# A change to a kernel

A Trainium2 kernel in raw Bass for eight cores. Each change is traced through the code before it is run; then its result is given, and at the end why.

## The inputs

From the reference program:

~~~python
D_MODEL = 1024
BATCH = 8
SEQ = 2048
DEPTH = 1
CTX_LEN = 256
GRID_W = 64
CHUNK = 64
EPS = 1e-6
RET_HEADS = 4
RET_DK = 256
RET_DV = 512
RET_QK = RET_HEADS * RET_DK
RET_V = RET_HEADS * RET_DV
ROPE_THETA = 10000.0
ROPE_FREQS = RET_DK // 4
SSD_INNER = 2 * D_MODEL
SSD_HEADDIM = 64
SSD_HEADS = SSD_INNER // SSD_HEADDIM
SSD_GROUPS = 8
SSD_HPG = SSD_HEADS // SSD_GROUPS
SSD_STATE = 128
SSD_BC = SSD_GROUPS * SSD_STATE
SSD_CONV_W = 5
SSD_CONV_DIM = SSD_INNER + 2 * SSD_BC
SSD_NORM_GROUP = SSD_INNER // SSD_GROUPS
N_BRANCH = 2
IN_SIZES = (RET_QK, RET_QK, RET_V, RET_V, SSD_INNER, SSD_CONV_DIM, 2 * SSD_HEADS, N_BRANCH * D_MODEL)
IN_OFFSETS = tuple(int(o) for o in np.cumsum(IN_SIZES)[:-1])
IN_DIM = int(sum(IN_SIZES))
def setup_inputs(seed: int = 0) -> dict:
    key = jax.random.key(seed)
    ks = jax.random.split(key, 20)
    nrm = lambda k, shape, scale: jax.random.normal(k, shape, jnp.float32) * scale
    x = nrm(ks[0], (BATCH, SEQ, D_MODEL), 1.0)
    c = nrm(ks[1], (BATCH, D_MODEL), 1.0)
    ctx = nrm(ks[2], (BATCH, CTX_LEN, D_MODEL), 1.0)
    c_ctx = nrm(ks[3], (D_MODEL,), 1.0)
    w_mod = nrm(ks[4], (DEPTH, D_MODEL, 3 * D_MODEL), 0.5 * D_MODEL ** -0.5)
    b_mod = nrm(ks[5], (DEPTH, 3 * D_MODEL), 0.02)
    norm_pre_w = 1.0 + nrm(ks[6], (DEPTH, D_MODEL), 0.02)
    norm_post_w = 1.0 + nrm(ks[7], (DEPTH, D_MODEL), 0.02)
    w_in = nrm(ks[8], (DEPTH, D_MODEL, IN_DIM), D_MODEL ** -0.5)
    gamma0 = 1.0 - 2.0 ** (-5.0 - np.arange(RET_HEADS))
    ret_decay = (jnp.asarray(np.log(gamma0 / (1.0 - gamma0)), jnp.float32)[None, None, :]
                 + nrm(ks[9], (DEPTH, 2, RET_HEADS), 0.1))
    ret_gn_w = 1.0 + nrm(ks[10], (DEPTH, RET_V), 0.02)
    ssd_conv_w = nrm(ks[11], (DEPTH, SSD_CONV_W, SSD_CONV_DIM), SSD_CONV_W ** -0.5)
    ssd_conv_b = nrm(ks[12], (DEPTH, SSD_CONV_DIM), 0.02)
    dt0 = jnp.exp(jax.random.uniform(ks[13], (DEPTH, 2, SSD_HEADS), jnp.float32,
                                     float(np.log(1e-3)), float(np.log(1e-1))))
    ssd_dt_bias = dt0 + jnp.log(-jnp.expm1(-dt0))
    ssd_a_log = jnp.log(jax.random.uniform(ks[14], (DEPTH, 2, SSD_HEADS), jnp.float32, 1.0, 16.0))
    ssd_D = 1.0 + nrm(ks[15], (DEPTH, SSD_HEADS), 0.1)
    ssd_norm_w = 1.0 + nrm(ks[16], (DEPTH, SSD_INNER), 0.02)
    w_ret_o = nrm(ks[17], (DEPTH, RET_V, D_MODEL), RET_V ** -0.5)
    w_ssd_o = nrm(ks[18], (DEPTH, SSD_INNER, D_MODEL), SSD_INNER ** -0.5)
    w_out = nrm(ks[19], (DEPTH, D_MODEL, D_MODEL), D_MODEL ** -0.5)
    return {'x': x, 'c': c, 'ctx': ctx, 'c_ctx': c_ctx, 'w_mod': w_mod, 'b_mod': b_mod,
            'norm_pre_w': norm_pre_w, 'norm_post_w': norm_post_w, 'w_in': w_in,
            'ret_decay': ret_decay, 'ret_gn_w': ret_gn_w, 'ssd_conv_w': ssd_conv_w,
            'ssd_conv_b': ssd_conv_b, 'ssd_dt_bias': ssd_dt_bias, 'ssd_a_log': ssd_a_log,
            'ssd_D': ssd_D, 'ssd_norm_w': ssd_norm_w, 'w_ret_o': w_ret_o, 'w_ssd_o': w_ssd_o,
            'w_out': w_out}
~~~

## The kernel

This version passes the check below. Parts that the changes do not touch are left out, as marked.

~~~python
import numpy as np
import ml_dtypes
from contextlib import ExitStack
import concourse.bass as bass
import concourse.mybir as mybir
from concourse.bass_utils import run_bass_kernel_spmd
F32 = mybir.dt.float32
BF16 = mybir.dt.bfloat16
AF = mybir.ActivationFunctionType
ALU = mybir.AluOpType
EPS = 1e-6
NTOK = 2304
NCTX = 256
NLAT = 2048
V_NPW, V_BMOD, V_CONVW, V_CONVB, V_GNW, V_SNW, V_D, V_DTB, V_AL, NV = 0, 8, 32, 192, 224, 240, 256, 272, 273, 274
R_NPOST, R_BG, R_D, R_DTB, R_ALOG, R_RDEC, NR = 0, 1024, 2048, 2080, 2144, 2208, 2216
RS = 2048
def order(keys):
    return {k: i + 1 for i, k in enumerate(keys)}
def build_program():
    nc = bass.Bass("TRN2", target_bir_lowering=False)
    def din(name, shape, dt=F32):
        return nc.dram_tensor(name, list(shape), dt, kind="ExternalInput").ap()
    x_d = din("x", [NLAT, 1024])
# ... lines 25 to 43 left out
    yrT_d = nc.dram_tensor("yrT_scr", [2048, NLAT], BF16, kind="Internal").ap()
# ... lines 45 to 48 left out
    ysT_d = nc.dram_tensor("ysT_scr", [2048, NLAT], BF16, kind="Internal").ap()
    w_in_v = w_in_d.rearrange("(kc p) n -> p kc n", p=128)
    w_mod_v = w_mod_d.rearrange("(kc p) n -> p kc n", p=128)
    w_out_v = w_out_d.rearrange("(kc p) n -> p kc n", p=128)
    w_o_v = [w_ret_o_d.rearrange("(kc p) n -> p kc n", p=128), w_ssd_o_d.rearrange("(kc p) n -> p kc n", p=128)]
    with ExitStack() as st:
        def sb(name, shape, dt, stack=st):
            return stack.enter_context(nc.sbuf_tensor(name, list(shape), dt))
        def sem(name):
            return st.enter_context(nc.semaphore(name))
        ps_all = st.enter_context(nc.psum_tensor("ps_all", [128, 4096], F32))
        def bank(i, n=1):
            return ps_all[:, i * 512:(i + n) * 512]
        hT = sb("hT", [128, 8, NTOK], BF16)
        vecs = sb("vecs_s", [128, NV], F32)
# ... lines 64 to 74 left out
        with ExitStack() as ph:
# ... lines 76 to 107 left out
            def sync_0(e):
                for dst, src in ((vecs, vecs_d), (identb, identb_d), (swapb, swapb_d), (ropec, ropec_d)):
                    e.dma_start(out=dst[:], in_=src[:, :]).then_inc(s_const, 16)
# ... lines 111 to 117 left out
                for t in range(18):
                    if t >= 3:
                        e.wait_ge(s_xb, t - 2)
                    src = ctx_d[t * 128:(t + 1) * 128, :] if t < 2 else x_d[(t - 2) * 128:(t - 1) * 128, :]
                    e.dma_start(out=xt0[t % 3][:], in_=src).then_inc(s_xt[t % 3], 16)
# ... lines 123 to 138 left out
            def vector_0(e):
# ... lines 140 to 145 left out
                e.tensor_tensor(out=modv[:], in0=ps_mod.rearrange("p (a b) -> p a b", b=2),
                                in1=vecs[:, V_BMOD:V_BMOD + 24].unsqueeze(2).broadcast_to([128, 24, 2]), op=ALU.add).then_inc(s_modv, 1)
                e.wait_ge(s_modv, 1)
                e.scalar_tensor_tensor(out=sc1[:], in0=modv[:, 8:16, :], scalar=1.0,
                                       in1=vecs[:, V_NPW:V_NPW + 8].unsqueeze(2).broadcast_to([128, 8, 2]),
                                       op0=ALU.add, op1=ALU.mult).then_inc(s_modv, 1)
                e.tensor_copy(out=shf[:], in_=modv[:, 0:8, :]).then_inc(s_modv, 1)
                e.tensor_tensor(out=Gt0[:], in0=ps_gate, in1=rowsb[:, 1024:2048], op=ALU.add).then_inc(s_gt, 1)
                e.wait_ge(s_gt, 1)
                e.tensor_tensor(out=Gt0[:], in0=Gt0[:], in1=rowsb[:, 0:1024], op=ALU.mult).then_inc(s_gt, 1)
                e.wait_ge(s_modv, 3)
                for t in range(18):
# ... lines 158 to 163 left out
                    e.tensor_scalar(out=xb0[t % 2][:], in0=xt0[t % 3][:], scalar1=rs0[:, t:t + 1], scalar2=None, op0=ALU.mult).then_inc(s_xb, 1)
# ... lines 165 to 200 left out
        s_yst = [sem("s_yst%d" % i) for i in range(2)]
        with ExitStack() as ph:
            wst = [sb("wstR%d" % i, [128, 8, 256], F32, ph) for i in range(2)]
            wbf = [sb("wbfR%d" % i, [128, 8, 256], BF16, ph) for i in range(3)]
            KT = sb("KT", [128, 2, NTOK], BF16, ph)
            QT = sb("QT", [128, 2, NLAT], BF16, ph)
# ... lines 207 to 238 left out
            s_wst = [sem("s_wstR%d" % i) for i in range(2)]
# ... lines 240 to 303 left out
            def sync_R(e):
                def load(h, u):
                    n = N_UNIT[h, u] - 1
                    if n >= 2:
                        e.wait_ge(s_cast, n - 1)
                    c0 = unit_col(h, u)
                    e.dma_start(out=wst[n % 2][:], in_=w_in_v[:, :, c0:c0 + 256]).then_inc(s_wst[n % 2], 16)
# ... lines 311 to 313 left out
                for h in range(4):
# ... lines 315 to 319 left out
                    for c in range(8):
                        n = 8 * h + c
                        e.wait_ge(s_yc, n + 1)
                        dst = yrT_d[h * 512:(h + 1) * 512, 256 * c:256 * c + 256].rearrange("(fc p) t -> p fc t", p=128)
                        e.dma_start(out=dst, in_=yT[n % 2][:]).then_inc(s_yst[n % 2], 16)
                for i in range(2):
                    e.wait_ge(s_yst[i], 16 * 16)
                end_phase(e, 2)
            def scalar_R(e):
# ... lines 329 to 341 left out
                def cast(h, u):
                    n = N_UNIT[h, u] - 1
                    e.wait_ge(s_wst[n % 2], 16 * (n // 2 + 1))
                    if n >= 3:
                        e.wait_ge(s_psp, UNIT_END[n - 3])
                    e.activation(out=wbf[n % 3][:], in_=wst[n % 2][:], func=AF.Copy).then_inc(s_cast, 1)
                def state_copy(h, d, j):
                    n = 16 * h + 8 * d + j
                    e.wait_ge(s_up, n + 1)
                    if d == 0:
                        dst = Sb[:, 7 - j, :]
                    else:
                        dst = Sf[j % 2][:]
                        if 8 * h + j >= 2:
                            e.wait_ge(s_y, 2 * (8 * h + j - 1))
                    e.activation(out=dst, in_=S32[d][:], func=AF.Copy).then_inc(s_scp, 1)
                def key_evac(h, j):
# ... lines 359 to 361 left out
                    for p in range(2):
                        ins = e.activation(out=Ktm[0][:, t0 + p:t0 + n:2, :], in_=pst[:, 0:n * 256].rearrange("p (t i) -> p t i", i=256)[:, p:n:2, :],
                                           func=AF.Copy, scale=t_kd[0][p])
                    ins.then_inc(s_kf, 1)
                def evac(h, u, done):
                    if unit_of(u) not in done:
                        done.add(unit_of(u))
                        cast(h, unit_of(u))
                    bk = PSP[USES.index(u) % 5]
                    e.wait_ge(s_psp, N_PSP[(h,) + u])
                    if u[0] == "s1" and u[3] < 0:
                        e.activation(out=KT[:, u[2], 0:256], in_=bank(bk)[:, 0:256], func=AF.Copy).then_inc(s_pa, 1)
                    elif u[0] == "s1":
# ... lines 375 to 377 left out
                        e.activation(out=xsb[n % 3][:], in_=bank(bk), func=AF.Copy, scale=1.0 if u[1] == "k" else 1.0 / 16.0).then_inc(s_pa, 1)
                    elif u[0] == "v":
                        e.activation(out=Vt[:, u[2], u[1] * 256:(u[1] + 1) * 256], in_=bank(bk)[:, 0:256], func=AF.Copy).then_inc(s_pa, 1)
# ... lines 381 to 383 left out
                for h in range(4):
# ... lines 385 to 390 left out
                    for m in MIX:
                        if m == "g":
                            evac(h, next(gs), done)
                        elif m[0] == "t":
# ... lines 395 to 397 left out
                    for c in range(10):
# ... lines 399 to 413 left out
                        if c >= 2:
                            n = 8 * h + c - 2
                            e.wait_ge(s_trR, n + 1)
                            if n >= 2:
                                e.wait_ge(s_yst[n % 2], 16 * (n // 2))
                            e.activation(out=yT[n % 2][:].rearrange("p f (q i) -> p q f i", q=2),
                                         in_=pst[:, 0:1024].rearrange("p (q f i) -> p q f i", q=2, f=4), func=AF.Copy).then_inc(s_yc, 1)
                end_phase(e, 2)
            def vector_R(e):
                def update(h, d, j):
# ... lines 424 to 434 left out
                    else:
                        e.scalar_tensor_tensor(out=S32[d][:], in0=S32[d][:], scalar=t_g[d], in1=psd, op0=ALU.mult, op1=ALU.add).then_inc(s_up, 1)
                def key_evac(h, j):
                    e.wait_ge(s_kf, 5 * h + j + 1)
                    t0, n = KGRP[j]
                    for p in range(2):
                        ins = e.tensor_scalar(out=Ktm[1][:, t0 + p:t0 + n:2, :], in0=pst[:, 0:n * 256].rearrange("p (t i) -> p t i", i=256)[:, p:n:2, :],
                                              scalar1=t_kd[1][p], scalar2=None, op0=ALU.mult)
                    ins.then_inc(s_kb, 1)
                for h in range(4):
                    e.wait_ge(s_t1a, h + 1)
                    e.scalar_tensor_tensor(out=tab[:, 0:512], in0=rtab[:, 0:512], scalar=nlg[:, h:h + 1], in1=tab[:, 0:512],
                                           op0=ALU.mult, op1=ALU.max).then_inc(s_tmx, 1)
                    for i, u in enumerate(KQ):
                        if u[0] == "s1" and u[3] < 0:
                            continue
# ... lines 451 to 454 left out
                        if u[0] == "s1":
# ... lines 456 to 458 left out
                            e.scalar_tensor_tensor(out=v3(rt[2 * (n % 2)][:]), in0=v3(bank(bk)), scalar=1.0 if kind == "k" else 1.0 / 16.0,
                                                   in1=cosb[dc][:, crow, :], op0=ALU.mult, op1=ALU.mult).then_inc(s_pd, 1)
                        else:
                            e.wait_ge(s_psp, N_PSP[(h,) + u])
                            e.tensor_tensor(out=v3(rt[2 * (n % 2) + 1][:]), in0=v3(bank(bk)), in1=sinb[dc][:, crow, :], op=ALU.mult).then_inc(s_pd, 1)
                    e.wait_ge(s_tab, h + 1)
                    for m in MIX:
                        if m[0] == "t":
                            key_evac(h, int(m[1]))
                        elif m[0] == "s":
                            update(h, 0, int(m[1]))
                    e.wait_ge(s_rope, 16 * (h + 1))
                    for c in range(9):
                        if c < 8:
# ... lines 473 to 477 left out
                            e.tensor_tensor(out=M[n % 2][:], in0=bank(6).rearrange("p (k i) -> p k i", k=2), in1=t_mask, op=ALU.mult).then_inc(s_mask, 1)
                            e.tensor_tensor(out=Qf[n % 2][:], in0=QT[:, :, 256 * c:256 * c + 256], in1=t_row[0].unsqueeze(1).broadcast_to([128, 2, 256]),
                                            op=ALU.mult).then_inc(s_qf, 1)
                        if c >= 1:
# ... lines 482 to 494 left out
                            for qt in range(2):
                                sl = 2 * (n % 2) + qt
                                e.wait_ge(s_rc, 2 * n + qt + 1)
                                e.scalar_tensor_tensor(out=nmr[:, sl:sl + 1], in0=mv[:, sl, 0:1], scalar=-1.0, in1=rstd[:, sl:sl + 1],
                                                       op0=ALU.mult, op1=ALU.mult).then_inc(s_nm, 1)
                end_phase(e, 2)
            def tensor_R(e):
                def project(h, u, done):
# ... lines 503 to 510 left out
                    elif h >= 1:
# ... lines 512 to 520 left out
                    if unit_of(u) not in done:
                        done.add(unit_of(u))
                        e.wait_ge(s_cast, un + 1)
                    for kc in range(8):
                        if u[0] == "s1":
                            t0, n = (0, 256) if u[3] < 0 else (256 + u[3] * 512, 512)
                            ins = e.matmul(bank(bk)[:, 0:n], lhsT=wv[:, kc, u[2] * 128:(u[2] + 1) * 128], rhs=hT[:, kc, t0:t0 + n],
                                           start=(kc == 0), stop=(kc == 7))
                        else:
                            ins = e.matmul(bank(bk)[:, 0:256], lhsT=hT[:, kc, u[2] * 128:(u[2] + 1) * 128], rhs=wv[:, kc, :],
                                           start=(kc == 0), stop=(kc == 7))
# ... lines 532 to 566 left out
                for h in range(4):
# ... lines 568 to 571 left out
                    for m in MIX:
                        if m == "g":
                            project(h, next(gs), done)
                        elif m[0] == "t":
# ... lines 576 to 615 left out
            def gpsimd_R(e):
                for h in range(4):
                    for x in ROT:
# ... lines 619 to 621 left out
                        dst = KT[:, dc, 256 + qb * 512:256 + (qb + 1) * 512] if kind == "k" else QT[:, dc, qb * 512:(qb + 1) * 512]
                        e.tensor_tensor(out=dst, in0=rt[2 * (n % 2)][:], in1=rt[2 * (n % 2) + 1][:], op=ALU.add).then_inc(s_rope, 1)
                    e.wait_ge(s_rope, 16 * (h + 1))
                    e.wait_ge(s_tab, h + 1)
                    for c in range(9):
                        if c < 8:
# ... lines 628 to 630 left out
                            e.tensor_tensor(out=Qb[n % 2][:], in0=QT[:, :, 256 * c:256 * c + 256], in1=t_row[1].unsqueeze(1).broadcast_to([128, 2, 256]),
                                            op=ALU.mult).then_inc(s_qb, 1)
                        if c >= 1:
                            n = 8 * h + c - 1
                            for qt in range(2):
                                e.wait_ge(s_yn, 2 * n + qt + 1)
                                if n >= 2:
                                    e.wait_ge(s_trR, n - 1)
                                e.tensor_tensor(out=yg[2 * (n % 2) + qt][:], in0=yn[qt][:], in1=Gs[:, 2 * (c - 1) + qt, :], op=ALU.mult).then_inc(s_yg, 1)
                end_phase(e, 2)
            sync_R(nc.sync)
            scalar_R(nc.scalar)
# ... lines 643 to 650 stand in the diff
            identf = sb("identf_s", [64, 64], F32, ph)
            msk = sb("msk", [64, NTOK], F32, ph)
            dt = sb("dt", [64, NTOK], F32, ph)
            av = sb("av", [64, NTOK], F32, ph)
            cum = sb("cum", [64, NTOK], F32, ph)
            nl = sb("nl", [64, NTOK], F32, ph)
            wt = sb("wt", [64, NTOK], F32, ph)
            rest = [sb("rest%d" % i, [64, NTOK], F32, ph) for i in range(2)]
            hi = [[sb("hi%d_%d" % (i, k), [64, NTOK], BF16, ph) for k in range(3)] for i in range(2)]
            ec = sb("ec", [64, NLAT], BF16, ph)
            tot = sb("tot", [64, 17], F32, ph)
            ets = sb("ets", [64, 16], F32, ph)
# ... lines 663 to 692 left out
            def sync_D(e):
                e.dma_start(out=wdtf[:], in_=w_in_v[:, :, 12288:12352]).then_inc(s_wdt, 16)
# ... lines 695 to 699 left out
                e.dma_start(out=etp[:], in_=et_d.rearrange("a s -> (a s)").unsqueeze(0).partition_broadcast(128)).then_inc(s_etp, 16)
# ... lines 701 to 709 left out
            def scalar_D(e):
                e.activation(out=aexp[:], in_=vecs[0:64, V_AL:V_AL + 1], func=AF.Exp).then_inc(s_aexp, 1)
                e.wait_ge(s_wdt, 16)
                e.activation(out=wdt[:], in_=wdtf[:], func=AF.Copy).then_inc(s_wdtc, 1)
                for b in range(5):
                    t0, n = (0, 256) if b == 0 else (256 + (b - 1) * 512, 512)
                    e.wait_ge(s_dtp, b + 1)
                    e.activation(out=dt[:, t0:t0 + n], in_=bank(b)[0:64, 0:n], func=AF.Exp, bias=vecs[0:64, V_DTB:V_DTB + 1]).then_inc(s_dte, 1)
# ... lines 718 to 728 left out
                e.activation(out=hi[0][0][:], in_=cum[:], func=AF.Copy).then_inc(s_hi, 1)
# ... lines 730 to 732 left out
                e.activation(out=hi[1][0][:], in_=nl[:], func=AF.Copy).then_inc(s_hi, 1)
                for i in range(2):
                    e.wait_ge(s_r1, i + 1)
                    e.activation(out=hi[i][1][:], in_=rest[i][:], func=AF.Copy).then_inc(s_mid, 1)
                for j in range(3):
                    e.wait_ge(s_wtr, j + 1)
                    e.activation(out=wall[:, 6 * j:6 * j + 6, :], in_=bank(5 + j)[:, 0:384].rearrange("p (t q) -> p t q", q=64),
                                 func=AF.Copy).then_inc(s_wtc, 1)
                end_phase(e, 3)
            def vector_D(e):
# ... lines 743 to 746 left out
                e.tensor_scalar(out=av[:], in0=dt[:], scalar1=aexp[:, 0:1], scalar2=-1.0, op0=ALU.mult, op1=ALU.mult).then_inc(s_av, 1)
                e.wait_ge(s_av, 1)
                e.wait_ge(s_cD, 32)
                e.tensor_tensor_scan(out=cum[:], data0=msk[:], data1=av[:], initial=0.0, op0=ALU.mult, op1=ALU.add).then_inc(s_scan, 1)
# ... lines 751 to 758 left out
                e.tensor_tensor(out=cum[32:64, :], in0=cum[32:64, :], in1=av[32:64, :], op=ALU.add).then_inc(s_cum, 1)
# ... lines 760 to 763 left out
                e.tensor_tensor(out=wt[:, 0:NCTX], in0=tot[:, 0:1].broadcast_to([64, NCTX]), in1=nl[:, 0:NCTX], op=ALU.add).then_inc(s_wsum, 1)
                e.tensor_tensor(out=lat(wt), in0=tot[:, 1:17].unsqueeze(2).broadcast_to([64, 16, 128]), in1=lat(nl), op=ALU.add).then_inc(s_wsum, 1)
# ... lines 766 to 772 left out
            def tensor_D(e):
                e.wait_ge(s_wdtc, 1)
                for b in range(5):
                    t0, n = (0, 256) if b == 0 else (256 + (b - 1) * 512, 512)
                    for kc in range(8):
                        ins = e.matmul(bank(b)[0:64, 0:n], lhsT=wdt[:, kc, :], rhs=hT[:, kc, t0:t0 + n], start=(kc == 0), stop=(kc == 7))
# ... lines 779 to 794 left out
        s_yd = [sem("sS_yd%d" % k) for k in range(2)]
        with ExitStack() as ph:
            wst = sb("wstS", [128, 8, 128], F32, ph)
# ... lines 798 to 801 left out
            BT = sb("BT", [128, 2308], BF16, ph)
# ... lines 803 to 821 left out
            etv = etp[:].rearrange("p (d g h s) -> p d g h s", d=2, g=8, h=4)
            b5b = bank(5).bitcast(BF16)
            s_cS = sem("sS_cS")
            s_wst = sem("sS_wstS")
# ... lines 826 to 836 left out
            s_add = sem("sS_add")
            s_scp = sem("sS_scpS")
            s_sg = [sem("sS_sg%d" % i) for i in range(2)]
# ... lines 840 to 860 left out
            N_PP = order(PP)
# ... lines 862 to 864 left out
            N_U = order(UNITS)
# ... lines 866 to 878 left out
            N_B5 = order(B5)
# ... lines 880 to 894 left out
            def sync_S(e):
                def wload(u):
# ... lines 897 to 900 left out
                    e.dma_start(out=wst[:], in_=w_in_v[:, :, c0:c0 + 128]).then_inc(s_wst, 16)
                def segload(g, b):
# ... lines 903 to 905 left out
                    for d in range(2):
                        h0 = 32 * d + 4 * g
                        e.dma_start(out=segt[n % 2][32 * d:32 * d + 3, 512:2560].rearrange("p (h t) -> p h t", h=4),
                                    in_=rr_d[0, :, h0:h0 + 4, b * 512:(b + 1) * 512]).then_inc(s_sg[n % 2], 16)
                        for k in range(3):
                            e.dma_start(out=segt[n % 2][32 * d + 3 + 4 * k:32 * d + 7 + 4 * k, 0:512],
                                        in_=rr_d[1, k, h0:h0 + 4, b * 512:(b + 1) * 512]).then_inc(s_sg[n % 2], 16)
# ... lines 913 to 920 left out
                def store(g, b):
                    for k in range(2):
                        e.wait_ge(s_yo, 8 * g + 2 * b + k + 1)
                        e.dma_start(out=ysT_d[g * 256 + k * 128:g * 256 + (k + 1) * 128, b * 512:(b + 1) * 512], in_=yo[k][:]).then_inc(s_yd[k], 16)
# ... lines 925 to 967 left out
                for k in range(2):
                    e.wait_ge(s_yd[k], 16 * 32)
                end_phase(e, 4)
            def scalar_S(e):
                def cast(u):
                    n = N_U[u] - 1
                    e.wait_ge(s_wst, 16 * (n + 1))
                    if n >= 3:
                        e.wait_ge(s_pp, U_END[UNITS[n - 3]])
                    e.activation(out=wbf[n % 3][:], in_=wst[:], func=AF.Copy).then_inc(s_cast, 1)
                def raw_evac(x):
# ... lines 979 to 986 left out
                    e.activation(out=raw[k % 2][:, r0:r0 + w], in_=bank(6 + (n - 1) % 2)[:, 0:w], func=AF.Copy).then_inc(s_pev, 1)
# ... lines 988 to 993 left out
                def conv_silu(g, k):
# ... lines 995 to 1005 left out
                    else:
                        dst = BT if k == 2 else xsT[g % 2][k]
                        e.activation(out=dst[:], in_=acc[:], func=AF.Silu, bias=bias).then_inc(s_xs, 1)
                def tr_evac(g, k, i):
# ... lines 1010 to 1014 left out
                    dst = B_tm[:, 6 * i:6 * i + 6, :] if k == 2 else xs_tm[g % 2][:, 6 * i:6 * i + 6, k * 128:(k + 1) * 128]
                    e.activation(out=dst, in_=b5b[:, 0:768].rearrange("p (a b) -> p a b", b=128), func=AF.Copy).then_inc(s_b5r, 1)
# ... lines 1017 to 1028 left out
                def state_copy(g, s):
                    e.wait_ge(s_add, 16 * g + s + 1)
                    if g >= 1:
                        e.wait_ge(s_y, 16 * g)
                    e.activation(out=S_st[:, s:32 - s:31 - 2 * s, :], in_=S32[s % 2][:].rearrange("p (d q) -> p d q", d=2), func=AF.Copy).then_inc(s_scp, 1)
# ... lines 1034 to 1060 left out
                for g in range(8):
# ... lines 1062 to 1083 left out
                    for c in range(16):
# ... lines 1085 to 1090 left out
                        if g < 7:
                            if c < 14:
                                raw_evac(l_list(g)[c])
                            if c in (2, 6):
                                cast((g + 1, 2 + (c - 2) // 4))
                            if c in (11, 14):
                                cast((g + 1, "z%d" % ((c - 11) // 3)))
# ... lines 1098 to 1106 left out
            def vector_S(e):
                def tap(g, k, kk):
                    n = 5 * (4 * g + k) + kk
                    lo = 260 if k == 3 else 0
                    src = raw[k % 2][:, lo + kk:2308 + kk]
                    wk = vecs[:, V_CONVW + kk * 32 + chan(g, k):V_CONVW + kk * 32 + chan(g, k) + 1]
                    if kk == 0:
# ... lines 1114 to 1116 left out
                        e.tensor_scalar(out=acc[:, lo:], in0=src, scalar1=wk, scalar2=None, op0=ALU.mult).then_inc(s_tap, 1)
                    else:
                        e.wait_ge(s_tap, n)
                        e.scalar_tensor_tensor(out=acc[:, lo:], in0=src, scalar=wk, in1=acc[:, lo:], op0=ALU.mult, op1=ALU.add).then_inc(s_tap, 1)
                def chain(g, s):
                    n = 16 * g + s
                    dst = S32[s % 2][:]
# ... lines 1124 to 1126 left out
                    if s == 0:
                        e.wait_ge(s_st, n + 1)
                        e.tensor_copy(out=dst, in_=ds).then_inc(s_add, 1)
                        return
                    e.wait_ge(s_add, n)
                    e.tensor_tensor(out=dst.rearrange("p (d h q) -> p d h q", d=2, h=4), in0=S32[1 - s % 2][:].rearrange("p (d h q) -> p d h q", d=2, h=4),
                                    in1=etv[:, :, g, :, s].unsqueeze(3).broadcast_to([128, 2, 4, 64]), op=ALU.mult).then_inc(s_mul, 1)
                    e.wait_ge(s_mul, 15 * g + s)
                    e.wait_ge(s_st, n + 1)
                    e.tensor_tensor(out=dst, in0=dst, in1=ds, op=ALU.add).then_inc(s_add, 1)
                def mask(g, c):
# ... lines 1138 to 1143 left out
                    e.tensor_tensor(out=Ms[c % 2][:], in0=sc.unsqueeze(1).broadcast_to([128, 8, 128]),
                                    in1=Dec[c % 2][:].rearrange("p (a i) -> p a i", i=128), op=ALU.mult).then_inc(s_m, 1)
                def carry(g, c):
# ... lines 1147 to 1151 left out
                    e.tensor_tensor(out=Cs[c % 2][:], in0=CT[:, 260 + c * 128:388 + c * 128].unsqueeze(1).broadcast_to([128, 8, 128]),
                                    in1=Eb[n % 2][:], op=ALU.mult).then_inc(s_cs, 1)
                def skip_term(g, b):
# ... lines 1155 to 1157 left out
                    for k in range(2):
                        e.scalar_tensor_tensor(out=tt[k][:], in0=xsT[g % 2][k][:, 260 + b * 512:772 + b * 512], scalar=vecs[:, V_D + 2 * g + k:V_D + 2 * g + k + 1],
                                               in1=bank(k), op0=ALU.mult, op1=ALU.add).then_inc(s_stt, 1)
                def normed(g, b):
                    e.wait_ge(s_rst, 4 * g + b + 1)
                    for k in range(2):
                        if 4 * g + b >= 1:
                            e.wait_ge(s_yd[k], 16 * (4 * g + b))
                        e.tensor_tensor(out=yo[k][:], in0=tt[k][:], in1=rst[:], op=ALU.mult).then_inc(s_yo, 1)
# ... lines 1167 to 1195 left out
            def tensor_S(e):
                def proj(x):
# ... lines 1198 to 1205 left out
                    for kc in range(8):
                        ins = e.matmul(bank(6 + (n - 1) % 2)[:, 0:cnt], lhsT=w[:, kc, :], rhs=hT[:, kc, t0:t0 + cnt], start=(kc == 0), stop=(kc == 7))
                    ins.then_inc(s_pp, 1)
                def tr(g, k, i):
# ... lines 1210 to 1213 left out
                    src = BT if k == 2 else xsT[g % 2][k]
                    for j in range(6):
                        t = 6 * i + j
                        u0 = t * 128 if t < 2 else 260 + (t - 2) * 128
                        ins = e.transpose(b5b[:, j * 128:(j + 1) * 128], src[:, u0:u0 + 128], identb[:])
# ... lines 1219 to 1225 left out
                def state(g, s):
# ... lines 1227 to 1234 left out
                    if s >= 4:
                        e.wait_ge(s_add, n - 3)
# ... lines 1237 to 1241 left out
                def seg(g, c):
# ... lines 1243 to 1247 left out
                    if c == 0:
                        e.wait_ge(s_add, 16 * (g + 1))
                    if c % 4 == 0:
                        e.wait_ge(s_sg[b % 2], 128 * (b // 2 + 1))
                    st = segt[b % 2]
                    for d in range(2):
                        e.matmul(bank(2 + d).rearrange("p (h i) -> p h i", h=4), lhsT=identb[:], rhs=negm[:, d:d + 1, :].broadcast_to([128, 4, 128]),
                                 start=True, stop=False)
                        ins = e.matmul(bank(2 + d).rearrange("p (h i) -> p h i", h=4), lhsT=st[32 * d:32 * d + 32, i0:i0 + 128],
                                       rhs=st[32 * d:32 * d + 32, 512:2560].rearrange("p (h t) -> p h t", h=4)[:, :, i0:i0 + 128], start=False, stop=True)
# ... lines 1258 to 1266 left out
                def out(g, c):
# ... lines 1268 to 1272 left out
                    elif c % 4 == 0:
# ... lines 1274 to 1327 left out
            def gpsimd_S(e):
# ... lines 1329 to 1333 left out
                def gate(g, b):
                    for k in range(2):
                        e.wait_ge(s_stt, 8 * g + 2 * b + k + 1)
                        e.wait_ge(s_pev, N_PP[g, "z", 7])
                        e.tensor_tensor(out=tt[k][:], in0=tt[k][:], in1=szT[:, k, b * 512:(b + 1) * 512], op=ALU.mult).then_inc(s_gz, 1)
                def scaled(g, u):
# ... lines 1340 to 1345 left out
                    for d in range(2):
                        t = step_tiles(u)[d]
                        ins = e.tensor_tensor(out=xw[:, n % 4, d, :].rearrange("p (h q) -> p h q", h=4), in0=xs_tm[g % 2][:, t, :].rearrange("p (h q) -> p h q", h=4),
                                              in1=wall[:, t, 32 * d + 4 * g:32 * d + 4 * g + 4].unsqueeze(2).broadcast_to([128, 4, 64]), op=ALU.mult)
# ... lines 1350 to 1354 left out
                        gate(g - 1, 3)
                    for u in range(4, 17):
                        scaled(g, u)
                    for b in range(3):
                        gate(g, b)
                    if g < 7:
                        for u in range(4):
                            scaled(g + 1, u)
                gate(7, 3)
                end_phase(e, 4)
            sync_S(nc.sync)
            scalar_S(nc.scalar)
# ... lines 1367 to 1390 stand in the diff
            s_mm = sem("s_mm")
            s_mT = sem("s_mT")
            s_po = sem("s_po")
            s_ssF = sem("s_ssF")
            s_sum = sem("s_sum")
            s_rtF = sem("s_rtF")
            s_rcF = sem("s_rcF")
            s_oF = sem("s_oF")
# ... lines 1399 to 1448 stand in the diff
                e.wait_ge(s_add, 16)
                e.dma_start(out=out_d[15 * 128:16 * 128, :], in_=oF[1][:]).then_inc(s_out[1], 16)
                for i in range(2):
# ... lines 1452 to 1478 stand in the diff
                        e.wait_ge(s_sum, t)
                    for half in range(2):
                        ins = e.activation(out=junkF[:, half, :], in_=bank(4 + 2 * (t % 2) + half), func=AF.Square, accum_out=ssf[:, half:half + 1])
                    ins.then_inc(s_ssF, 1)
                    e.wait_ge(s_sum, t + 1)
                    if t >= 1:
                        e.wait_ge(s_oF, t)
# ... lines 1486 to 1504 stand in the diff
                    e.tensor_tensor(out=ssf[:, 2:3], in0=ssf[:, 0:1], in1=ssf[:, 1:2], op=ALU.add).then_inc(s_sum, 1)
                    e.wait_ge(s_rtF, t + 1)
                    e.reciprocal(out=ssf[:, 3:4], in_=ssf[:, 3:4]).then_inc(s_rcF, 1)
# ... lines 1508 to 1572 stand in the diff
            vector_F(nc.vector)
            tensor_F(nc.tensor)
            gpsimd_F(nc.gpsimd)
    return nc
def host_constants():
    bf = ml_dtypes.bfloat16
    identb = np.eye(128, dtype=np.float32).astype(bf)
    swap = np.zeros((128, 128), np.float32)
    for m in range(64):
        swap[m + 64, m] = 1.0
        swap[m, m + 64] = 1.0
    swapb = swap.astype(bf)
    inv_freq = (10000.0 ** (-np.arange(64, dtype=np.float32) / 64.0)).astype(np.float32)
# ... lines 1586 to 1589 left out
    a0 = (rows[None, :] * fr[:, None]).astype(np.float32)
    a1 = (cols[None, :] * fr[:, None]).astype(np.float32)
    ropec = np.concatenate([np.cos(a0), np.cos(a1), np.sin(a0) * sign[:, None], np.sin(a1) * sign[:, None]], axis=1).astype(np.float32)
# ... lines 1593 to 1613 left out
def host_inputs(inputs):
# ... lines 1615 to 1618 left out
    vecs = np.concatenate([
# ... lines 1620 to 1623 left out
    assert vecs.shape == (128, NV)
# ... lines 1625 to 1629 left out
    shared = dict(
        w_mod=np.ascontiguousarray(inputs["w_mod"][0], f), w_in=np.ascontiguousarray(inputs["w_in"][0], f),
        w_ret_o=np.ascontiguousarray(inputs["w_ret_o"][0], f), w_ssd_o=np.ascontiguousarray(inputs["w_ssd_o"][0], f),
        w_out=np.ascontiguousarray(inputs["w_out"][0], f), vecs=vecs, rows=rows)
# ... lines 1634 to 1647 left out
~~~

## The check

Each version is built for the chip and then run in the instruction-level simulator with its race detector on. The run must end, and the outputs must be finite and agree with the reference within bounds. A version can fail by a data race, a semaphore race, a deadlock, NaN or inf, wrong values, a read of memory that it has not written, or a refusal by the build. The simulator fills memory that was never written with NaN and refuses most reads of bytes that still belong to an earlier tile. The race detector takes semaphore waits and drains, with what follows from them, as order. Queue order serves between TensorE's matmuls and transposes, except in the row-tile case below; on another engine it does not order a compute instruction's write after an earlier compute instruction's read, whatever the distance. It also counts as data races, when nothing orders them, two engines on one PSUM bank and 32-partition quadrant, reads included; two matmuls from different row tiles of one tiling mode into one bank and quadrant; and two Pool instructions in which different Q7 cores both read or both write the same 16 partitions, the cores being counted from each operand's start partition. A wait on an engine's compute instruction covers its earlier compute instructions. Most reads of SBUF or PSUM bytes last written under another tensor's name are refused, padding included.

## Change 1, to the kernel above

~~~diff
--- before.py
+++ after.py
@@ -643,8 +643,9 @@
             vector_R(nc.vector)
             tensor_R(nc.tensor)
             gpsimd_R(nc.gpsimd)
-        wall = sb("wall", [128, 18, 64], F32)
-        etp = sb("etp", [128, 1024], F32)
+        tabs = st.enter_context(ExitStack())
+        wall = sb("wall", [128, 18, 64], F32, tabs)
+        etp = sb("etp", [128, 1024], F32, tabs)
         with ExitStack() as ph:
             wdtf = sb("wdtf", [128, 8, 64], F32, ph)
             wdt = sb("wdt", [128, 8, 64], BF16, ph)
@@ -1367,24 +1368,26 @@
             vector_S(nc.vector)
             tensor_S(nc.tensor)
             gpsimd_S(nc.gpsimd)
+        tabs.close()
         with ExitStack() as ph:
             mT = sb("mT", [128, 8, NLAT], BF16, ph)
-            wA = sb("wA", [128, 16, 1024], BF16, ph)
-            wG = sb("wG", [128, 8, 1024], BF16, ph)
-            yblk = [sb("yblk%d" % i, [128, 16, 512], BF16, ph) for i in range(2)]
+            yb = [sb("yb%d" % i, [128, 16, 512], BF16, ph) for i in range(4)]
+            wA = [sb("wA%d" % i, [128, 16, 128], BF16, ph) for i in range(3)]
+            wG = [sb("wG%d" % i, [128, 8, 128], BF16, ph) for i in range(3)]
+            wO = sb("wO", [128, 8, 1024], BF16, ph)
+            wst = [sb("wstF%d" % i, [128, 8, 128], F32, ph) for i in range(3)]
             sg = [sb("sg%d" % i, [128, 512], F32, ph) for i in range(2)]
             tm = [sb("tm%d" % i, [128, 512], F32, ph) for i in range(2)]
-            xF = [sb("xF%d" % i, [128, 1024], F32, ph) for i in range(2)]
+            xF = [wA[i][:].rearrange("p a b -> p (a b)").bitcast(F32) for i in range(2)]
             oF = [sb("oF%d" % i, [128, 1024], F32, ph) for i in range(2)]
-            junkF = sb("junkF", [128, 2, 512], BF16, ph)
+            junkF = wG[0][:].rearrange("p a b -> p (a b)").rearrange("p (h q) -> p h q", h=2)
             ssf = sb("ssf", [128, 4], F32, ph)
             Gt = sb("Gt", [128, 1024], F32, ph)
-            wst = [sb("wstF%d" % i, [128, 8, 256], F32, ph) for i in range(2)]
-            s_wst = [sem("s_wstF%d" % i) for i in range(2)]
+            s_wst = [sem("s_wstF%d" % i) for i in range(3)]
             s_gtl = sem("s_gtl")
             s_wA = sem("s_wA")
             s_wG = sem("s_wG")
-            s_yb = [sem("s_yb%d" % i) for i in range(2)]
+            s_yb = [sem("s_yb%d" % i) for i in range(4)]
             s_pA = sem("s_pA")
             s_pG = sem("s_pG")
             s_sg = sem("s_sg")
@@ -1399,50 +1402,61 @@
             s_add = sem("s_add")
             s_xF = [sem("s_xF%d" % i) for i in range(2)]
             s_out = [sem("s_out%d" % i) for i in range(2)]
-            PIECES = [(br, cu, what) for br in range(2) for cu in range(4) for what in ("a0", "a1", "g")] + [(2, cu, "o") for cu in range(4)]
+            PIECES = [(br, fo, what) for br in range(2) for fo in range(8) for what in (("a0", "a1", "g") if br == 0 else ("a0", "a1", "g", "o"))]
+            IDX = [(br, fo, tb) for br in range(2) for fo in range(8) for tb in range(4)]
+            N_IDX = order(IDX)
+            N_P = order(PIECES)
             N_WA = order(p for p in PIECES if p[2][0] == "a")
             N_WG = order(p for p in PIECES if p[2][0] != "a")
-            IDX = [(br, tb, fo) for br in range(2) for tb in range(4) for fo in range(8)]
-            N_IDX = order(IDX)
-            def cast_done(e, p):
-                if p in N_WA:
-                    e.wait_ge(s_wA, N_WA[p])
-                else:
-                    e.wait_ge(s_wG, N_WG[p])
             def sync_F(e):
-                def load(n):
-                    br, cu, what = PIECES[n]
-                    if n >= 2:
-                        cast_done(e, PIECES[n - 2])
-                    if what == "g":
-                        src = w_in_v[:, :, 12352 + br * 1024 + cu * 256:12352 + br * 1024 + cu * 256 + 256]
-                    elif what == "o":
-                        src = w_out_v[:, :, cu * 256:(cu + 1) * 256]
-                    else:
-                        src = w_o_v[br][:, int(what[1]) * 8:int(what[1]) * 8 + 8, cu * 256:(cu + 1) * 256]
-                    e.dma_start(out=wst[n % 2][:], in_=src).then_inc(s_wst[n % 2], 16)
+                def load(br, fo):
+                    for p in PIECES:
+                        if p[0:2] != (br, fo):
+                            continue
+                        n = N_P[p] - 1
+                        if n >= 3:
+                            q = PIECES[n - 3]
+                            if q[2][0] == "a":
+                                e.wait_ge(s_wA, N_WA[q])
+                            else:
+                                e.wait_ge(s_wG, N_WG[q])
+                        what = p[2]
+                        if what == "g":
+                            src = w_in_v[:, :, 12352 + br * 1024 + fo * 128:12352 + br * 1024 + fo * 128 + 128]
+                        elif what == "o":
+                            src = w_out_v[:, :, fo * 128:(fo + 1) * 128]
+                        else:
+                            src = w_o_v[br][:, int(what[1]) * 8:int(what[1]) * 8 + 8, fo * 128:(fo + 1) * 128]
+                        e.dma_start(out=wst[n % 3][:], in_=src).then_inc(s_wst[n % 3], 16)
+                def yload(br, tb):
+                    if br == 1:
+                        e.wait_ge(s_pA, N_IDX[0, 7, tb])
+                    scr = yrT_d if br == 0 else ysT_d
+                    e.dma_start(out=yb[tb][:], in_=scr[:, tb * 512:(tb + 1) * 512].rearrange("(kc p) t -> p kc t", p=128)).then_inc(s_yb[tb], 16)
+                for i in range(2):
+                    e.wait_ge(s_yst[i], 16 * 16)
+                for k in range(2):
+                    e.wait_ge(s_yd[k], 16 * 32)
+                load(0, 0)
+                yload(0, 0)
+                yload(0, 1)
+                load(0, 1)
+                yload(0, 2)
+                yload(0, 3)
                 e.dma_start(out=Gt[:], in_=gt_d[0:1, :].partition_broadcast(128)).then_inc(s_gtl, 16)
-                for br in range(2):
-                    for n in range(12 * br, 12 * br + 12):
-                        load(n)
-                    if br == 0:
-                        for i in range(2):
-                            e.wait_ge(s_yst[i], 16 * 16)
-                    else:
-                        for k in range(2):
-                            e.wait_ge(s_yd[k], 16 * 32)
-                    scr = yrT_d if br == 0 else ysT_d
-                    for tb in range(4):
-                        k = 4 * br + tb
-                        if k >= 2:
-                            e.wait_ge(s_pA, 8 * (k - 1))
-                        e.dma_start(out=yblk[k % 2][:], in_=scr[:, tb * 512:(tb + 1) * 512].rearrange("(kc p) t -> p kc t", p=128)).then_inc(s_yb[k % 2], 16)
-                for n in range(24, 28):
-                    load(n)
+                for fo in range(2, 8):
+                    load(0, fo)
+                load(1, 0)
+                load(1, 1)
+                for tb in range(4):
+                    yload(1, tb)
+                for fo in range(2, 8):
+                    load(1, fo)
+                e.wait_ge(s_pA, 64)
                 for t in range(16):
                     if t >= 2:
                         e.wait_ge(s_add, t - 1)
-                    e.dma_start(out=xF[t % 2][:], in_=x_d[t * 128:(t + 1) * 128, :]).then_inc(s_xF[t % 2], 16)
+                    e.dma_start(out=xF[t % 2], in_=x_d[t * 128:(t + 1) * 128, :]).then_inc(s_xF[t % 2], 16)
                     if t >= 1:
                         e.wait_ge(s_add, t)
                         e.dma_start(out=out_d[(t - 1) * 128:t * 128, :], in_=oF[(t - 1) % 2][:]).then_inc(s_out[(t - 1) % 2], 16)
@@ -1452,27 +1466,30 @@
                     e.wait_ge(s_out[i], 16 * 8)
                 end_phase(e, 5)
             def scalar_F(e):
-                def cast(n):
-                    br, cu, what = PIECES[n]
-                    e.wait_ge(s_wst[n % 2], 16 * (n // 2 + 1))
-                    if br == 1:
-                        e.wait_ge(s_pG, 32)
-                    if what == "o":
-                        e.wait_ge(s_pA, 64)
-                    dst = wG[:, :, cu * 256:(cu + 1) * 256] if what == "g" else wA[:, 0:8, cu * 256:(cu + 1) * 256]
-                    e.activation(out=dst, in_=wst[n % 2][:], func=AF.Copy).then_inc(s_wG, 1)
-                for br in range(2):
-                    for cu in range(4):
-                        cast(12 * br + 3 * cu + 2)
-                    for tb in range(4):
-                        for fo in range(8):
-                            n = N_IDX[br, tb, fo]
-                            e.wait_ge(s_pG, n)
-                            if n >= 3:
-                                e.wait_ge(s_mm, n - 2)
-                            e.activation(out=sg[n % 2][:], in_=bank(2 + fo % 2), func=AF.Sigmoid).then_inc(s_sg, 1)
-                for n in range(24, 28):
-                    cast(n)
+                def cast(br, fo):
+                    for p in PIECES:
+                        if p[0:2] != (br, fo) or p[2][0] == "a":
+                            continue
+                        n = N_P[p] - 1
+                        m = 8 * br + fo
+                        e.wait_ge(s_wst[n % 3], 16 * (n // 3 + 1))
+                        if p[2] == "g":
+                            if m >= 3:
+                                e.wait_ge(s_pG, 4 * (m - 2))
+                            e.activation(out=wG[m % 3][:], in_=wst[n % 3][:], func=AF.Copy).then_inc(s_wG, 1)
+                        else:
+                            e.activation(out=wO[:, :, fo * 128:(fo + 1) * 128], in_=wst[n % 3][:], func=AF.Copy).then_inc(s_wG, 1)
+                cast(0, 0)
+                cast(0, 1)
+                for (br, fo, tb) in IDX:
+                    n = N_IDX[br, fo, tb]
+                    m = 8 * br + fo
+                    if tb == 1 and m + 2 < 16:
+                        cast((m + 2) // 8, (m + 2) % 8)
+                    e.wait_ge(s_pG, n)
+                    if n >= 3:
+                        e.wait_ge(s_mm, n - 2)
+                    e.activation(out=sg[n % 2][:], in_=bank(2 + n % 2), func=AF.Sigmoid).then_inc(s_sg, 1)
                 for t in range(16):
                     e.wait_ge(s_po, t + 1)
                     if t >= 1:
@@ -1486,19 +1503,18 @@
                     e.activation(out=ssf[:, 3:4], in_=ssf[:, 2:3], func=AF.Sqrt, scale=1.0 / 1024.0, bias=EPS).then_inc(s_rtF, 1)
                 end_phase(e, 5)
             def vector_F(e):
-                for br in range(2):
-                    for tb in range(4):
-                        for fo in range(8):
-                            n = N_IDX[br, tb, fo]
-                            e.wait_ge(s_pA, n)
-                            e.wait_ge(s_sg, n)
-                            if br == 0:
-                                dst = mT[:, fo, tb * 512:(tb + 1) * 512]
-                            else:
-                                dst = tm[n % 2][:]
-                                if n >= 35:
-                                    e.wait_ge(s_mT, n - 34)
-                            e.tensor_tensor(out=dst, in0=bank(fo % 2), in1=sg[n % 2][:], op=ALU.mult).then_inc(s_mm, 1)
+                for (br, fo, tb) in IDX:
+                    n = N_IDX[br, fo, tb]
+                    e.wait_ge(s_pA, n)
+                    e.wait_ge(s_sg, n)
+                    if br == 0:
+                        dst = mT[:, fo, tb * 512:(tb + 1) * 512]
+                    else:
+                        dst = tm[n % 2][:]
+                        if n >= 35:
+                            e.wait_ge(s_mT, n - 34)
+                    e.tensor_tensor(out=dst, in0=bank(n % 2), in1=sg[n % 2][:], op=ALU.mult).then_inc(s_mm, 1)
+                e.wait_ge(s_gtl, 16)
                 for t in range(16):
                     po = bank(4 + 2 * (t % 2), 2)
                     e.wait_ge(s_ssF, t + 1)
@@ -1508,65 +1524,66 @@
                     e.wait_ge(s_rcF, t + 1)
                     if t >= 2:
                         e.wait_ge(s_out[t % 2], 16 * (t // 2))
-                    if t == 0:
-                        e.wait_ge(s_gtl, 16)
                     e.scalar_tensor_tensor(out=oF[t % 2][:], in0=po, scalar=ssf[:, 3:4], in1=Gt[:], op0=ALU.mult, op1=ALU.mult).then_inc(s_oF, 1)
                 end_phase(e, 5)
             def tensor_F(e):
-                for br in range(2):
-                    for tb in range(4):
-                        k = 4 * br + tb
-                        e.wait_ge(s_yb[k % 2], 16 * (k // 2 + 1))
-                        for fo in range(8):
-                            n = N_IDX[br, tb, fo]
-                            if tb == 0:
-                                e.wait_ge(s_wA, N_WA[br, fo // 2, "a1"])
-                                e.wait_ge(s_wG, N_WG[br, fo // 2, "g"])
-                            if n >= 3:
-                                e.wait_ge(s_mm, n - 2)
-                            for kc in range(16):
-                                ins = e.matmul(bank(fo % 2), lhsT=wA[:, kc, fo * 128:(fo + 1) * 128], rhs=yblk[k % 2][:, kc, :], start=(kc == 0), stop=(kc == 15))
-                            ins.then_inc(s_pA, 1)
-                            for kc in range(8):
-                                ins = e.matmul(bank(2 + fo % 2), lhsT=wG[:, kc, fo * 128:(fo + 1) * 128], rhs=hT[:, kc, 256 + tb * 512:256 + (tb + 1) * 512],
-                                               start=(kc == 0), stop=(kc == 7))
-                            ins.then_inc(s_pG, 1)
+                for (br, fo, tb) in IDX:
+                    n = N_IDX[br, fo, tb]
+                    m = 8 * br + fo
+                    if tb == 0:
+                        e.wait_ge(s_wA, N_WA[br, fo, "a1"])
+                        e.wait_ge(s_wG, N_WG[br, fo, "g"])
+                    if fo == 0:
+                        e.wait_ge(s_yb[tb], 16 * (br + 1))
+                    if n >= 3:
+                        e.wait_ge(s_mm, n - 2)
+                    for kc in range(8):
+                        ins = e.matmul(bank(2 + n % 2), lhsT=wG[m % 3][:, kc, :], rhs=hT[:, kc, 256 + tb * 512:256 + (tb + 1) * 512], start=(kc == 0), stop=(kc == 7))
+                    ins.then_inc(s_pG, 1)
+                    for kc in range(16):
+                        ins = e.matmul(bank(n % 2), lhsT=wA[m % 3][:, kc, :], rhs=yb[tb][:, kc, :], start=(kc == 0), stop=(kc == 15))
+                    ins.then_inc(s_pA, 1)
                 for t in range(16):
                     po = bank(4 + 2 * (t % 2), 2)
                     if t == 0:
-                        e.wait_ge(s_wG, 12)
-                    e.wait_ge(s_mT, 8 * (t // 4) + 8)
+                        e.wait_ge(s_wG, N_WG[1, 7, "o"])
+                    if t % 4 == 0:
+                        e.wait_ge(s_mT, 29 + t // 4)
                     if t >= 2:
                         e.wait_ge(s_oF, t - 1)
                     for half in range(2):
                         for kc in range(8):
-                            ins = e.matmul(po[:, half * 512:(half + 1) * 512], lhsT=mT[:, kc, t * 128:(t + 1) * 128], rhs=wA[:, kc, half * 512:(half + 1) * 512],
+                            ins = e.matmul(po[:, half * 512:(half + 1) * 512], lhsT=mT[:, kc, t * 128:(t + 1) * 128], rhs=wO[:, kc, half * 512:(half + 1) * 512],
                                            start=(kc == 0), stop=(kc == 7))
                     ins.then_inc(s_po, 1)
                 end_phase(e, 5)
             def gpsimd_F(e):
-                for br in range(2):
+                def cast(br, fo):
+                    m = 8 * br + fo
                     scol = V_GNW if br == 0 else V_SNW
-                    for cu in range(4):
-                        for kh in range(2):
-                            n = 12 * br + 3 * cu + kh
-                            e.wait_ge(s_wst[n % 2], 16 * (n // 2 + 1))
-                            if br == 1:
-                                e.wait_ge(s_pA, 32)
-                            for kc in range(8):
-                                ins = e.tensor_scalar(out=wA[:, kh * 8 + kc, cu * 256:(cu + 1) * 256], in0=wst[n % 2][:, kc, :],
-                                                      scalar1=vecs[:, scol + kh * 8 + kc:scol + kh * 8 + kc + 1], scalar2=0.0, op0=ALU.mult, op1=ALU.add)
-                            ins.then_inc(s_wA, 1)
-                for tb in range(4):
-                    for fo in range(8):
-                        n = N_IDX[1, tb, fo]
+                    for kh in range(2):
+                        n = N_P[br, fo, "a%d" % kh] - 1
+                        e.wait_ge(s_wst[n % 3], 16 * (n // 3 + 1))
+                        if m >= 3:
+                            e.wait_ge(s_pA, 4 * (m - 2))
+                        for kc in range(8):
+                            ins = e.tensor_scalar(out=wA[m % 3][:, kh * 8 + kc, :], in0=wst[n % 3][:, kc, :],
+                                                  scalar1=vecs[:, scol + kh * 8 + kc:scol + kh * 8 + kc + 1], scalar2=0.0, op0=ALU.mult, op1=ALU.add)
+                        ins.then_inc(s_wA, 1)
+                for m in range(10):
+                    cast(m // 8, m % 8)
+                for fo in range(8):
+                    for tb in range(4):
+                        n = N_IDX[1, fo, tb]
                         e.wait_ge(s_mm, n)
                         dst = mT[:, fo, tb * 512:(tb + 1) * 512]
                         e.tensor_tensor(out=dst, in0=dst, in1=tm[n % 2][:], op=ALU.add).then_inc(s_mT, 1)
+                        if tb == 1 and fo + 2 < 8:
+                            cast(1, fo + 2)
                 for t in range(16):
                     e.wait_ge(s_oF, t + 1)
                     e.wait_ge(s_xF[t % 2], 16 * (t // 2 + 1))
-                    e.tensor_tensor(out=oF[t % 2][:], in0=oF[t % 2][:], in1=xF[t % 2][:], op=ALU.add).then_inc(s_add, 1)
+                    e.tensor_tensor(out=oF[t % 2][:], in0=oF[t % 2][:], in1=xF[t % 2], op=ALU.add).then_inc(s_add, 1)
                 end_phase(e, 5)
             sync_F(nc.sync)
             scalar_F(nc.scalar)
~~~

### Trace

1. The diff hunk by hunk.
   - `wall` and `etp` move to a nested stack `tabs`, which is closed after phase S.
   - Phase F buffers: four `yb`, three each of `wA`, `wG` and `wst`, a separate `wO`. `xF` becomes an fp32 view of `wA[0]`/`wA[1]`, and `junkF` a view of `wG[0]`. `s_wst` grows to 3 semaphores and `s_yb` to 4.
   - `PIECES` has 3 entries per `fo` for `br` 0 and 4 (a0, a1, g, o) for `br` 1. `IDX` becomes (br, fo, tb).
   - `sync_F`: `load(br, fo)` over a 3-slot ring, `yload`, then a wait `s_pA` 64 before the `xF` loads.
   - `scalar_F`: the g and o casts run two columns ahead, at `tb == 1`, before the sigmoid.
   - `vector_F`: banks `n % 2`; the `s_gtl` wait moves ahead of the output loop.
   - `tensor_F`: gate matmuls first, banks `2 + n % 2` and `n % 2`; `wO` in the output product; `s_mT` thresholds 29 to 32.
   - `gpsimd_F`: casts for m = 0..9, then adds, with `cast(1, fo + 2)` after each `tb == 1` add.

2. Space, bytes per partition. Old phase F: mT 32768, wA 32768, wG 16384, yblk 32768, sg and tm 8192, xF 8192, oF 8192, junkF 2048, ssf 16, Gt 4096, wst 16384, total 161808, plus wall 4608 and etp 4096 = 170512. New: mT 32768, yb 65536, wA 12288, wG 6144, wO 16384, wst 12288, sg and tm 8192, oF 8192, ssf 16, Gt 4096 = 165904. The new phase is smaller and earlier phases keep their sizes. The stack closes in order, since phase S's `ph` is already gone when `tabs.close()` runs.

3. The aliases. Could a load of `xF` overwrite a live `wA`? `wA[0]` last serves m = 15 and `wA[1]` m = 13; `e.wait_ge(s_pA, 64)` stands before the first `xF` DMA and covers all those matmuls. `junkF` is `wG[0]`, last read at m = 15; the scalar write waits `s_po` 1, and that matmul follows on the TensorE queue. Both views keep their tensor's name, and their 1024 elements fit (4096 bytes as fp32, 2048 as bf16).

4. PSUM and the small buffers. For n = 3 the tensor queue waits `s_mm` 1 and writes banks 3 and 1, last used at n = 1. `s_mm` 1 follows `s_sg` 1, so both readers are finished. `sg[n % 2]` is rewritten only after `s_mm` n − 2. `tm` at n = 35 waits `s_mT` 1, the add that read n = 33. Output tile 0 waits `s_mT` 29, which is (1, 7, 0); t = 12 waits 32. These hold.

5. `yb` reuse. `yload(1, tb)` waits `s_pA` at `N_IDX[0, 7, tb]` = 29 + tb, the last reader of that slot in branch 0. `s_yb[tb]` reaches 16, then 32, as `16 * (br + 1)` asks. Each semaphore has one DMA in flight, as the Trainium skill's page on DMA asks.

6. The weight ring in branch 0. Piece n waits for the cast of n − 3, the same kind in the column before. For m = 3, a0 is piece 9, waiting on cast 6 (gpsimd, m = 2, no `s_pA` wait); g is piece 11, waiting on cast 8, done by scalar at m = 0, `tb == 1`. Gpsimd at m = 3 waits `s_pA` 4, which tensor reaches. Branch 0 advances.

7. The crossing into branch 1. (1, 0) is pieces 24 to 27 and (1, 1) is 28 to 31. Scalar casts (1, 1) at m = 7, `tb == 1`, before sigmoid 30. It needs piece 31 (o), whose load waits on cast 28, which is (1, 1, a0). Gpsimd does that in its first loop at m = 9 after `s_pA` 28, reachable with sigmoids up to 29 issued. Piece 30 waits on cast 27, made by scalar at m = 6. This crossing passes, and `s_wA` ends the first loop at 20.

8. The next column, m = 10, is pieces 32 (a0), 33 (a1), 34 (g), 35 (o). Does the extra `o` piece create a dependence on gpsimd that scalar cannot wait for?
   - Scalar arrives at `IDX` (1, 0, 1): n = 34, m = 8. `if tb == 1 and m + 2 < 16: cast((m + 2) // 8, (m + 2) % 8)` runs `cast(1, 2)` before the `s_pG` wait and sigmoid 34.
   - The g part: piece 34's load waits on cast 31, already done on scalar; `s_pG` 32 has been reached.
   - The o part: `e.wait_ge(s_wst[n % 3], 16 * (n // 3 + 1))` with n = 35 is `s_wst[2]` ≥ 192, which needs the load of piece 35.
   - Sync, before that load: `q = PIECES[n - 3]` is piece 32, (1, 2, a0), so it waits `s_wA` ≥ 16 + 5 = 21.

9. Who brings `s_wA` to 21? Only gpsimd's `cast(1, 2)`, because `for m in range(10)` stopped at (1, 1). It stands in the add loop at `if tb == 1 and fo + 2 < 8`, after the fo = 0, tb = 1 add. That add follows `e.wait_ge(s_mm, n)` with n = 34. Vector's 34th product waits `e.wait_ge(s_sg, n)` with n = 34, and sigmoid 34 sits on scalar behind the o cast.
   The cycle is scalar (piece 35) → sync (`s_wA` 21) → gpsimd (`s_mm` 34) → vector (`s_sg` 34) → scalar. The Trainium skill's PSUM page calls the ScalarE, VectorE and GpSimdE queues strict FIFO, so sigmoid 34 cannot overtake the cast.

10. Could some slack break it? `s_sg` has 33 increments, from n = 1 to 33, and no other source. `s_wst[2]` gets increments only from pieces with n % 3 = 2, and piece 35 is the 12th of them, so 192 needs it. `s_wA` has 20 from the ten columns before. No threshold is met early, so the stall does not depend on timing.

11. Weighing. The space, alias, bank and `yb` checks show nothing that fails sooner. A refusal of the chained rearrange and bitcast is a small remaining chance; `bank(5).bitcast(BF16)` already bitcasts an access pattern. The wait cycle at m = 8, tb = 1 is met on every schedule, before any output tile is formed, so the forecast is that the run stops there with four queues waiting on each other.

Verdict before the run: it deadlocks (chance of passing: 3 in 100).

### Result

The version deadlocked.

~~~text
DeadlockException: Deadlock detected!
simulate(): machine quiescent with 5 timeline(s) still parked — deadlock:
  Core 0: PL waits for DVE, DVE waits for ACT, ACT waits for SP, SP waits for PL.
  Core 0: PL is stuck at I-24853 (EventSemaphore, just before kernel.py:1580): s_mm (Sem224) is 33 and must be >= 34. DVE I-22508 (TensorTensor, kernel.py:1516) would add 1, but comes 1 instruction after I-22507, where DVE is stuck; 30 more instructions would add to it.
  Core 0: DVE is stuck at I-22507 (EventSemaphore, just before kernel.py:1516): s_sg (Sem223) is 33 and must be >= 34. ACT I-22179 (Activation, kernel.py:1492) would add 1, but comes 4 instructions after I-22175, where ACT is stuck; 30 more instructions would add to it.
  Core 0: ACT is stuck at I-22175 (EventSemaphore, just before kernel.py:1481): s_wstF2 (Sem213) is 176 and must be >= 192. SP I-21936 (DMACopy, kernel.py:1430) would add 16, but comes 1 instruction after I-21935, where SP is stuck; 6 more instructions would add to it.
  Core 0: SP is stuck at I-21935 (EventSemaphore, just before kernel.py:1430): s_wA (Sem215) is 20 and must be >= 21. PL I-24864 (TensorScalarPtr, kernel.py:1570) would add 1, but comes 11 instructions after I-24853, where PL is stuck; 11 more instructions would add to it.
  Core 0: PE is stuck at I-23641 (EventSemaphore, just before kernel.py:1541): s_mm (Sem224) is 33 and must be >= 34. DVE I-22508 (TensorTensor, kernel.py:1516) would add 1, but comes 1 instruction after I-22507, where DVE is stuck; 30 more instructions would add to it.
~~~

## Trying a fix

Steps 8 and 9 name this cycle: SP at `s_wA` 20 of 21, PL and DVE at 33 of 34, ACT at `s_wstF2` 176 of 192. A repair must free the `o` load from its own column's a0 cast; placing `o` first does that.

~~~diff
--- before.py
+++ after.py
@@ -1403,5 +1403,5 @@
             s_xF = [sem("s_xF%d" % i) for i in range(2)]
             s_out = [sem("s_out%d" % i) for i in range(2)]
-            PIECES = [(br, fo, what) for br in range(2) for fo in range(8) for what in (("a0", "a1", "g") if br == 0 else ("a0", "a1", "g", "o"))]
+            PIECES = [(br, fo, what) for br in range(2) for fo in range(8) for what in (("a0", "a1", "g") if br == 0 else ("o", "a0", "a1", "g"))]
             IDX = [(br, fo, tb) for br in range(2) for fo in range(8) for tb in range(4)]
             N_IDX = order(IDX)
~~~

Pieces 32 to 35 become o, a0, a1, g and wait on casts 29, 30, 31 and 32: two earlier gpsimd casts, an earlier scalar cast, and the `o` cast that scalar makes just before `g`. Later columns repeat this. Both cast orders and their counts follow `PIECES`; all `o` casts still precede the output product. No space changes. The remaining risk is a fault in the output loop, whose tiles the first run never reached. Chance of passing: 91 in 100.

The patched version passed the check.

The run confirms that the one-line order change frees the wait cycle and that the output loop also passes; the patched version was not run on a chip. It cures the fault without an added wait and keeps all the buffers and the casts two columns ahead. It gives up the old place of `o` in the ring, now ahead of its column's a0, a1 and g. Issuing the `o` cast after the sigmoid would also break the cycle (not run), so a repair did not have to free the `o` load from its column's a0 cast, as was said before the run.

## Why change 1 failed

The deciding rule comes from the code: each wait can be met only by an instruction queued behind another wait of the cycle. Before the change, scalar and gpsimd finished all of a branch's casts ahead of that branch's sigmoids and adds, so no cast stood behind an add. The Trainium skill calls the ScalarE, VectorE and GpSimdE queues strict FIFO, so a chip should hang too, provided the sync queue also keeps its order (not run).

The trace in hindsight. The forecast was right, and steps 8 and 9 decided it.

The result settles the doubt left in step 11: the rearranged and bitcast views of `wA` and `wG` were not refused, since the program was built and simulated. The spaces of step 2 and the aliases, banks and reuse of steps 3 to 5 hold in the patched version, whose only difference is the order of the pieces in a branch 1 column. No second fault was named.

To carry over. When weight casts on two engines share one staging ring and are moved into the compute loop, follow each ring slot back to the cast that frees it, and check that this cast does not wait on work queued behind the cast that needs the slot. Redo this where a column gains a piece, since the slot's predecessor may then belong to another engine.
